# A change to a kernel

A Trainium2 kernel in raw Bass. Each change is traced through the code before it is run; then its result is given, and at the end why.

## The inputs

From the reference program:

~~~python
D_MODEL = 1024
BATCH = 1
SEQ = 512
DEPTH = 2
CTX_LEN = 256
GRID_W = 64
POOL_WINDOWS = (2, 4, 8, 16)
POOL_GROUPS = len(POOL_WINDOWS)
POOL_GROUP_DIM = D_MODEL // 8
POOL_DIM = POOL_GROUPS * POOL_GROUP_DIM
MLA_HEADS = 8
QK_NOPE = 64
QK_ROPE = 32
V_DIM = 64
Q_LORA = D_MODEL // 4
KV_LORA = D_MODEL // 8
QK_DIM = QK_NOPE + QK_ROPE
KV_OFF = POOL_DIM + Q_LORA
MIX_IN = POOL_DIM + Q_LORA + KV_LORA + QK_ROPE
MIX_OUT = POOL_DIM + MLA_HEADS * V_DIM
ROPE_THETA = 10000.0
Q_BLOCK = 128
CONV_WIDTH = 31
N_EXPERTS = 16
EXPERT_FF = D_MODEL
CAPACITY_FACTOR = 2
EPS = 1e-6
N_EVEN = (DEPTH + 1) // 2
N_ODD = DEPTH // 2
kernel_name = "hybrid_pool_mla_conformer_ecmoe_dit"
_drawn_inputs = setup_inputs
def setup_inputs(seed: int = 0) -> dict:
    key = jax.random.key(seed)
    ks = jax.random.split(key, 32)
    nrm = lambda k, shape, s: jax.random.normal(k, shape, jnp.float32) * s
    D, L = D_MODEL, DEPTH
    return {
        "x": nrm(ks[0], (BATCH, SEQ, D), 1.0),
        "c": nrm(ks[1], (BATCH, D), 1.0),
        "ctx": nrm(ks[2], (BATCH, CTX_LEN, D), 1.0),
        "c_ctx": nrm(ks[3], (D,), 1.0),
        "ada_w": nrm(ks[4], (L, D, 6 * D), 0.5 * D ** -0.5),
        "ada_b": nrm(ks[5], (L, 6 * D), 0.02),
        "norm1_g": 1.0 + nrm(ks[6], (L, D), 0.02),
        "norm2_g": 1.0 + nrm(ks[7], (L, D), 0.02),
        "mix_w_in": nrm(ks[8], (N_EVEN, D, MIX_IN), D ** -0.5),
        "pool_w": nrm(ks[9], (N_EVEN, POOL_GROUPS, POOL_GROUP_DIM, POOL_GROUP_DIM), POOL_GROUP_DIM ** -0.5),
        "pool_scale": 1.0 + nrm(ks[10], (N_EVEN, POOL_DIM), 0.1),
        "q_norm_g": 1.0 + nrm(ks[11], (N_EVEN, Q_LORA), 0.02),
        "kv_norm_g": 1.0 + nrm(ks[12], (N_EVEN, KV_LORA), 0.02),
        "w_uq": nrm(ks[13], (N_EVEN, Q_LORA, MLA_HEADS * QK_DIM), Q_LORA ** -0.5),
        "w_ukv": nrm(ks[14], (N_EVEN, KV_LORA, MLA_HEADS * (QK_NOPE + V_DIM)), KV_LORA ** -0.5),
        "mix_w_out": nrm(ks[15], (N_EVEN, MIX_OUT, D), MIX_OUT ** -0.5),
        "conv_w_pw1": nrm(ks[16], (N_ODD, D, 2 * D), D ** -0.5),
        "conv_b_pw1": nrm(ks[17], (N_ODD, 2 * D), 0.02),
        "conv_w_dw": nrm(ks[18], (N_ODD, CONV_WIDTH, D), CONV_WIDTH ** -0.5),
        "conv_b_dw": nrm(ks[19], (N_ODD, D), 0.02),
        "conv_ln_g": 1.0 + nrm(ks[20], (N_ODD, D), 0.02),
        "conv_ln_b": nrm(ks[21], (N_ODD, D), 0.02),
        "conv_w_pw2": nrm(ks[22], (N_ODD, D, D), D ** -0.5),
        "conv_b_pw2": nrm(ks[23], (N_ODD, D), 0.02),
        "router_w": nrm(ks[24], (L, D, N_EXPERTS), D ** -0.5),
        "exp_wg": nrm(ks[25], (L, N_EXPERTS, D, EXPERT_FF), D ** -0.5),
        "exp_wu": nrm(ks[26], (L, N_EXPERTS, D, EXPERT_FF), D ** -0.5),
        "exp_wd": nrm(ks[27], (L, N_EXPERTS, EXPERT_FF, D), EXPERT_FF ** -0.5),
        "final_g": 1.0 + nrm(ks[28], (D,), 0.02),
    }
def setup_inputs(seed=0):
    import zlib
    import numpy as np
    out = dict(_drawn_inputs(seed))
    spreads = {}
    factors = {'ctx': 6.266,
     'c_ctx': 2.984,
     'norm1_g': 8.0,
     'norm2_g': 6.322,
     'q_norm_g': 8.0,
     'kv_norm_g': 8.0,
     'conv_b_pw1': 28.027,
     'conv_b_dw': 26.583,
     'conv_ln_g': 37.239,
     'conv_ln_b': 53.746,
     'conv_b_pw2': 28.82,
     'final_g': 7.479}
    for name, (base, spread) in spreads.items():
        noise = np.random.default_rng([zlib.crc32(name.encode()), seed]).standard_normal(out[name].shape)
        drawn = base * np.exp(spread * noise) if base else spread * noise
        out[name] = __import__('jax').numpy.asarray(drawn.astype(out[name].dtype))
    for name, factor in factors.items():
        out[name] = (out[name] * factor).astype(out[name].dtype)
    return out
~~~

## The kernel

This version passes the check below. Parts that the changes do not touch are left out, as marked.

~~~python
import concourse.bass as bass
import numpy as np
from concourse import mybir
from contextlib import ExitStack
D = 1024
N = 512
NCTX = 256
T = N // 128
CT = NCTX // 128
KT = T + CT
K8 = D // 128
HEADS = 8
# ... lines 13 to 20 left out
EARLY = 4
LATE = HEADS // 2
HOLES = (EARLY + LATE, SECTIONS - 1)
MIDDLE = (EARLY + LATE + 1, EARLY + LATE + 2)
# ... lines 25 to 29 left out
EXPERTS = 16
PAIRS = EXPERTS // 2
# ... lines 32 to 34 left out
SLOTS = 6
# ... lines 36 to 38 left out
WINDOWS = ((0, 98), (98, 98), (196, 98), (294, 75), (369, 98), (467, 45))
# ... lines 40 to 42 left out
def window_tiles(w):
    first, size = WINDOWS[w]
# ... lines 45 to 62 left out
def conv_tables():
# ... lines 64 to 69 left out
        last = np.cos(angle * ((at[:, None] * nyquist) % 128))
        return even, odd, last
    def packed(at):
        even, odd, last = waves(at)
        return even, np.where(freq == 0, last, odd)
    tab = np.zeros((128, TAB_WORDS))
    for i, (w, t) in enumerate(WINDOW_PARTS):
        first, size = WINDOWS[w]
# ... lines 78 to 105 left out
MID_TERMS = (("pwg", (0,), 0, 1), ("pwa", (0,), 1, 3), ("inv", (-1, 1), 3, 5), ("pwg", (1,), 5, 6), ("pwa", (1,), 6, 8))
MID_SUMMED = {(kind, (t + at[0], at[1]) if kind == "inv" else (t, at[0])): (t - 1, k0, k1)
# ... lines 108 to 126 stand in the diff
    return product_and_route("mix")
# ... lines 128 to 155 left out
ITEMS = L0 + MIX + CONV
IN_L1 = len(L0) + len(MIX)
PLACES = {(n >= IN_L1, kind, args): n for n, (kind, args, _) in enumerate(ITEMS)}
def place(layer, kind, *args):
    return PLACES[(layer == 1, kind, args)]
# ... lines 161 to 185 left out
def bank_of(n):
    return BANKS[n]
def drains(engine, through):
    return sum(e == engine for _, _, e in ITEMS[:through + 1])
PLACED = SLOTS + 3
SPARE = {n: n % PLACED - SLOTS for n in range(12 * (PAIRS - 1)) if n % PLACED >= SLOTS}
# ... lines 192 to 204 left out
GRANULE = {name: g for g, name in enumerate(ORDER)}
G_MIXIN, G_MIXOUT, G_PW1, G_PW2 = (GRANULE[(name, 0)] for name in ("mixin", "mixout", "pw1", "pw2"))
MOE_GRANULES = 12 * PAIRS
def by_quarters(j, q):
# ... lines 209 to 215 stand in the diff
    if name == "ada":
        return place(int(i >= 2 * SECTIONS - 2), "ada", i)
    if name == "pw1":
# ... lines 219 to 221 left out
class Chain:
    def __init__(self, eng, sem):
        self.eng, self.sem, self.n = eng, sem, 0
# ... lines 225 to 228 left out
def build(nc, x_in, c_in, ctx_in, cctx_in, ada_w, ada_b, norm1_g, norm2_g, mix_w_in, pool_w, pool_scale,
# ... lines 230 to 236 left out
    with stack:
        def sb(name, shape):
            return stack.enter_context(nc.sbuf_tensor(name, shape, fp32))
        def sem(name):
            return stack.enter_context(nc.semaphore(name))
        ring = sb("ring", [128, SLOTS, SLOT_WORDS])
        x = sb("x", [128, T, D])
        xn = sb("xn", [128, T, D])
        hT = sb("hT", [128, K8, N])
        ident = sb("ident", [128, 128])[:, :]
        ones = sb("ones", [128, 128])
        minus_half = sb("minus_half", [128, 1])
        cond_raw = sb("cond_raw", [128, 2, K8])
        cond = sb("cond", [128, K8, 32])
        ada_bias = sb("ada_bias", [128, 2, 6, K8])
# ... lines 252 to 258 stand in the diff
        ranked_mark = sb("ranked_mark", [128, 1])
        g1_row = sb("g1_row", [128, D])
        g2_row = sb("g2_row", [128, D])
# ... lines 262 to 346 left out
        token_col = cut(PAIRS)
# ... lines 348 to 353 stand in the diff
        take_far = cut(CAP)
        LISTS = 32 + EXPERTS
        assert take_far.offset + CAP <= hot.offset
# ... lines 357 to 376 left out
        xs_rows = xn[:, 0, :]
        gates_dram = [[nc.dram_tensor(f"gates{l}{s}", (D,), fp32, kind="Internal").ap() for s in (2, 5)]
                      for l in range(2)]
        xn_dram = [nc.dram_tensor(f"xn_rows{i}", (N, D), fp32, kind="Internal").ap() for i in range(2)]
# ... lines 381 to 387 stand in the diff
        ctx_arrived = [sem(f"ctx_arrived{t}") for t in range(CT)]
        modulated_v, modulated_s = sem("modulated_v"), sem("modulated_s")
        slot_in = [sem(f"slot_in{q}") for q in range(SLOTS)]
        spare_in = [sem(f"spare_in{i}") for i in range(5)]
        moe_used = sem("moe_used")
        ones_set, cond_ready, filled, drained_v, drained_s = map(
            sem, ("ones_set", "cond_ready", "filled", "drained_v", "drained_s"))
        drained = {"V": drained_v, "S": drained_s}
        v_chain, p_chain = sem("v_chain"), sem("p_chain")
        ssq_ready, rstd_ready, xn_ready, x_updated = map(sem, ("ssq_ready", "rstd_ready", "xn_ready", "x_updated"))
        cols_ready, gates_saved, g1_in, g2_in = map(sem, ("cols_ready", "gates_saved", "g1_in", "g2_in"))
        late_filled, late_rows, late_turned, late_summed, late_added, section_summed = map(
            sem, ("late_filled", "late_rows", "late_turned", "late_summed", "late_added", "section_summed"))
        lat_ssq_ready, lat_rstd_ready = sem("lat_ssq_ready"), sem("lat_rstd_ready")
        q_staged, k_staged, v_staged, q_projected, k_projected, q_nope_done, k_nope_done, q_rope_done = map(
            sem, ("q_staged", "k_staged", "v_staged", "q_projected", "k_projected", "q_nope_done", "k_nope_done",
                  "q_rope_done"))
        max_step, scores_ready, bias_ready, exp_done, recip_done, exp_scaled, pT_ready, pT_drained, o_ready, o_done = map(
            sem, ("max_step", "scores_ready", "bias_ready", "exp_done", "recip_done", "exp_scaled", "pT_ready",
                  "pT_drained", "o_ready", "o_done"))
        odd_keys_set = sem("odd_keys_set")
        aff_exp_done, aff_ready, slots_ready = map(sem, ("aff_exp_done", "aff_ready", "slots_ready"))
        shift_ready, ranked = sem("shift_ready"), sem("ranked")
        xn_saved, iota_set, hot_built, xs_filled, xs_drained_v, xs_drained_s = map(
            sem, ("xn_saved", "iota_set", "hot_built", "xs_filled", "xs_drained_v", "xs_drained_s"))
        rows_in = sem("rows_in")
        silu_done, act_done, aT_filled, aT_drained_v, aT_drained_s, y_done, scat_filled, scat_added = map(
            sem, ("silu_done", "act_done", "aT_filled", "aT_drained_v", "aT_drained_s", "y_done", "scat_filled",
                  "scat_added"))
        tables_in, sig_done, ln_stats_done, ln_rstd_done, ln_ready, bias_in, bias_added = map(
            sem, ("tables_in", "sig_done", "ln_stats_done", "ln_rstd_done", "ln_ready", "bias_in", "bias_added"))
        final_in, out_ready, out_done = sem("final_in"), sem("out_ready"), sem("out_done")
        block = stack.enter_context(nc.Block())
# ... lines 421 to 426 stand in the diff
        def slot(g):
            return ring[:, g % SLOTS, :]
        @block.sync
        def _(sp):
            sp.dma_start(cond_raw[:, 0, :], column(c_in[0, :])).then_inc(cond_in, 16)
            sp.dma_start(cond_raw[:, 1, :], column(cctx_in)).then_inc(cond_in, 16)
            sp.dma_start(ident, small_tab[:, 0:128]).then_inc(consts_in, 16)
            def slot_free(g):
                before = g - SLOTS
# ... lines 436 to 439 left out
                elif ORDER[before][0] == "late":
                    sp.wait_ge(late_filled, 2 * LATE)
                elif ORDER[before][0] == "mid":
                    sp.wait_ge(mid_sum, K8 * (len(MIDDLE) - 1) + K8 // 2 * (ORDER[before][1] + 1))
                elif ORDER[before] in (("ada", 4), ("ada", 5)):
                    sp.wait_ge(early_sum, K8 // 2 * (ORDER[before][1] - 3))
                elif ORDER[before] in (("ada", 6), ("ada", 7)):
                    sp.wait_ge(mix_sum, K8 // 2 * (ORDER[before][1] - 5))
# ... lines 448 to 454 stand in the diff
                    sp.dma_start(dst, src).then_inc(slot_in[g % SLOTS], 16)
            def load_rows(b):
                g = GRANULE[("ada", b)]
                rows = ada_w[0, :, :].rearrange("(p h k) n -> h p k n", h=2, k=4)
# ... lines 459 to 465 left out
            def late_slot(b):
# ... lines 467 to 472 stand in the diff
                          mix_w_in[0, :, :].rearrange("(h p k) n -> h p k n", h=2, k=4)[h, :, :, :])])
# ... lines 474 to 492 left out
            sp.dma_start(ukv, w_ukv[0, :, :]).then_inc(attn_w_in, 16)
# ... lines 494 to 505 stand in the diff
                slot_free(G_LATE + b)
# ... lines 507 to 518 stand in the diff
                width = 4 * D // len(dst)
                for i, part in enumerate(dst):
                    sp.dma_start(part, rows[:, i * width:(i + 1) * width]).then_inc(arrived, 16)
            def spare_free(l, i):
                if i in (0, 2, 3) and l == 0:
                    sp.wait_ge(o_done, HEADS)
# ... lines 525 to 531 stand in the diff
                    sp.wait_ge(xn_saved, 16 * T * (l + 1))
                    sp.wait_ge(x_updated, 8 * l + 8)
                    sp.wait_ge(drained_v, drains("V", place(l, "sel", HOLES[l], 1)))
                    sp.wait_ge(rows_in, 16 * (PAIRS * l + 1))
            def load_spare(l, n, i):
# ... lines 537 to 582 left out
            for h in range(2):
                sp.dma_start(pw1_rows[:, h, :], b_pw1[0, h * D:(h + 1) * D].unsqueeze(0).to_broadcast([128, D]))\
                  .then_inc(tables_in, 16)
# ... lines 586 to 593 stand in the diff
                sp.dma_start(slot(G_MID + b).rearrange("p (k n) -> p k n", k=4), rows[b, :, :, at:at + D])\
                  .then_inc(slot_in[(G_MID + b) % SLOTS], 16)
# ... lines 596 to 601 stand in the diff
                load_middle(1, b)
            for h in range(2):
                g = G_PW2 + h
# ... lines 605 to 615 left out
        def _(pe):
            def wait_granule(g):
                pe.wait_ge(slot_in[g % SLOTS], arrivals(g))
            def transpose(o, i, rows=128):
                return nc.tensor.transpose(o, i, ident[0:rows, 0:rows])
            def drained_through(n, engines="VS"):
                for e in engines:
                    if drains(e, n):
                        pe.wait_ge(drained[e], drains(e, n))
# ... lines 625 to 630 left out
            def section_turn(bank, s):
                for i in range(4):
                    last = transpose(PS[:, bank, 128 * i:128 * (i + 1)], ada_rows[:, s, i::4])
# ... lines 634 to 640 stand in the diff
                bank, before = bank_of(n)
                pe.wait_ge(drained[ITEMS[before][2]], drains(ITEMS[before][2], before))
                wait_granule(G_MIXIN)
                for k in range(4):
                    pe.wait_ge((modulated_v, modulated_s)[k % 2], k // 2 + 1)
                    nc.tensor.matmul(PS[:, bank, :], slot(G_MIXIN)[:, k * MIX_IN + g * 128:k * MIX_IN + (g + 1) * 128],
# ... lines 647 to 653 stand in the diff
                wait_granule(G_MIXOUT + half)
                for k in range(k0, k1):
                    w = slot(G_MIXOUT + half)[:, k * N:(k + 1) * N]
# ... lines 657 to 662 stand in the diff
                return nc.tensor.matmul(PS[0:size, bank, :],
                                        tab[rows, TAB_INV + WIN_ROWS * p:TAB_INV + WIN_ROWS * p + size],
                                        products[rows, 3 * p, :], start=p == 0, stop=p == 1)
# ... lines 666 to 668 left out
            def fill(n):
                l = n >= IN_L1
                kind, args, _ = ITEMS[n]
                bank, before = bank_of(n)
# ... lines 673 to 746 left out
                elif kind == "poolw":
                    g = args[0]
                    pe.wait_ge(pool_rows_in, 16)
                    pe.wait_ge(pooled, 4 - g)
                    last = nc.tensor.matmul(B, pool_rows[:, g, :], diffT[:, g, :], start=True, stop=True)
                elif kind == "value":
                    kt = args[0]
                    drained_through(place(0, "latT", kt - CT if kt >= CT else T + kt), "S")
                    pe.wait_ge(attn_w_in, 16 * 4)
# ... lines 756 to 783 stand in the diff
                        last = transpose(B[0:EXPERTS, i * 128:(i + 1) * 128], aff[:, 2 * args[0] + i, :])
# ... lines 785 to 811 left out
                    pe.wait_ge(drained_v, drains("V", place(1, "pwa", tiles[-1], 1)))
# ... lines 813 to 826 left out
                elif kind == "lnT":
                    w, i = args
                    size = WINDOWS[w][1]
                    pe.wait_ge(ln_ready, w + 1)
                    for q in range(4):
                        k = 4 * i + q
# ... lines 833 to 844 stand in the diff
                if ITEMS[n][:2] in FIRST_HALVES:
                    pool_half(FIRST_HALVES[ITEMS[n][:2]])
                fill(n)
            drained_through(len(L0) - 1)
            S = [PS[:, 2 * b:2 * b + 2, :].rearrange("p a b -> p (a b)") for b in range(2)]
# ... lines 850 to 867 left out
            def score(h, odd, qt):
# ... lines 869 to 951 left out
            mix_part(place(0, "mix", 0, 1), 0, K8 - 1)
            weigh(HEADS - 1, 1)
# ... lines 954 to 965 stand in the diff
                if 12 * j + q == SPARE_WORK:
                    pe.wait_ge(spare_in[3], 16 * (l + 1))
                    rows = spare_work
# ... lines 969 to 971 left out
                elif 12 * j + q in SPARE:
                    i = SPARE[12 * j + q]
                    turns = sum(at == i for at in SPARE.values())
# ... lines 975 to 977 left out
                    rows = spare[i]
                else:
                    n = GRANULE[(f"moe{l}", 12 * j + q)]
                    wait_granule(n)
                    rows = slot(n)
# ... lines 983 to 1021 left out
            def pair(l, j):
                g = j + PAIRS * l
                first, last_pair = j == 0, j == PAIRS - 1
                pe.wait_ge(xs_drained_v, g + 1)
                pe.wait_ge(xs_drained_s, g + 1)
                half_products(l, j, 0, xsT, 0, None if first else g - 1)
                half_products(l, j, 4, xsT, 2, None if first else g - 1)
                if not last_pair:
                    pe.wait_ge(silu_done, 2 * g + 2)
# ... lines 1031 to 1039 stand in the diff
                    scatter_part(g - 1, 7)
                pe.wait_ge(aT_drained_v, g + 1)
# ... lines 1042 to 1051 left out
                for j in range(PAIRS):
                    pair(l, j)
# ... lines 1054 to 1059 stand in the diff
        @block.scalar
        def _(act_e):
            sc = nc.scalar
            def square(m, source, junk):
                sc.activation(junk, source, ACT.Square, accum_out=ssq[:, m:m + 1]).then_inc(ssq_ready, 1)
            def save_rows(l, t):
# ... lines 1066 to 1072 stand in the diff
            def drain(n):
                l = int(n >= IN_L1)
                kind, args, engine = ITEMS[n]
                B = PS[:, bank_of(n)[0], :]
                if engine == "S":
                    act_e.wait_ge(filled, n + 1)
                    if drains("S", n - 1):
                        act_e.wait_ge(drained_s, drains("S", n - 1))
# ... lines 1081 to 1092 left out
                if kind in ("mix", "pw2") and args[1] == 1:
                    t = args[0]
                    act_e.wait_ge(x_updated, 8 * l + 2 * t + 2)
                    m = NORM[("n2", l)] + t
                    if t >= 2:
                        act_e.wait_ge(xn_saved, 16 * (T * l + t - 1))
                    square(m, x[:, t, :], xn[:, t % 2, :])
                    return
                if kind == "logit":
                    t = args[0]
                    act_e.wait_ge(drained_v, drains("V", n))
# ... lines 1104 to 1162 left out
                elif kind in ("hT", "h1T"):
# ... lines 1164 to 1167 left out
                    else:
                        act_e.wait_ge(cols_ready, 1)
                        for i in range(4):
                            k = 4 * half + i
                            last = sc.activation(hT[:, k, t * 128:(t + 1) * 128], B[:, i * 128:(i + 1) * 128],
                                                 ACT.Identity, bias=cols[:, 1, 0, 0, k:k + 1],
# ... lines 1174 to 1179 stand in the diff
                    w, i = args
                    first, size = WINDOWS[w]
# ... lines 1182 to 1185 left out
                last.then_inc(drained_s, 1)
            act_e.wait_ge(cond_in, 32)
# ... lines 1188 to 1199 stand in the diff
            for n in range(len(L0)):
                drain(n)
            S = [PS[:, 2 * b:2 * b + 2, :].rearrange("p a b -> p (a b)") for b in range(2)]
            def queries(h):
# ... lines 1204 to 1206 left out
                sc.activation(qT[0:NOPE, :], PS[0:NOPE, 7, :], ACT.Copy).then_inc(q_nope_done, 1)
# ... lines 1208 to 1293 left out
        def _(dve):
            v = nc.vector
            chain = Chain(dve, v_chain)
            def normalise(m, dst, src):
                dve.wait_ge(rstd_ready, m + 1)
                v.tensor_scalar(dst, src, rstd[:, m:m + 1], None, ALU.mult).then_inc(xn_ready, 1)
# ... lines 1300 to 1308 left out
            def section_sum(n, half, B):
                parts = B.rearrange("p (k i v c) -> p v k i c", k=4, i=4, v=2)[:, :, :, :, 0]
# ... lines 1311 to 1315 left out
            def residual(l, t, half, B):
# ... lines 1317 to 1320 left out
                dve.wait_ge(drained_v, drains("V", place(l, "pw2" if l else "mix", t, half)))
                if l:
                    dve.wait_ge(bias_added, t + 1)
# ... lines 1324 to 1330 stand in the diff
                v.tensor_reduce(shift_sums[:, :], shift_parts[:, :, :].rearrange("p k e -> p e k"), AX.X, ALU.add)\
                 .then_inc(shift_ready, 1)
            def choose(l):
                dve.wait_ge(drained_s, drains("S", place(l, "affT", 0)))
                rounds = CAP // 8
                src = affT[0:LISTS, :]
                for r in range(rounds):
# ... lines 1338 to 1349 left out
                    src = rest
# ... lines 1351 to 1443 left out
            def drain(n):
# ... lines 1445 to 1454 left out
                elif kind == "sel":
# ... lines 1456 to 1464 left out
                    section_bias(s, 1 if s in MIDDLE else 2).then_inc(drained_v, 1)
                    dve.wait_ge(drained_v, drains("V", n))
# ... lines 1467 to 1469 left out
                    return
# ... lines 1471 to 1477 stand in the diff
                        dve.wait_ge(drained_v, drains("V", n))
# ... lines 1479 to 1515 left out
                    last = v.tensor_copy(values[:, args[0], :], B)
# ... lines 1517 to 1524 stand in the diff
                    last = v.tensor_copy(hT[:, 4 * half:4 * half + 4, t * 128:(t + 1) * 128],
# ... lines 1526 to 1540 left out
                elif kind == "logit":
# ... lines 1542 to 1544 left out
                    chain(v.scalar_tensor_tensor(shifted[:, t, :], B[:, 0:EXPERTS], rstd[:, m:m + 1], shift_row[:, :],
                                                 ALU.mult, ALU.add))
# ... lines 1547 to 1560 stand in the diff
                    v.tensor_copy(token_col, B[:, 0:PAIRS])
# ... lines 1562 to 1584 left out
                elif kind == "inv":
                    w, h = args
                    size = WINDOWS[w][1]
# ... lines 1588 to 1602 left out
                        dve.wait_ge(ln_ready, w + 1)
                    return
# ... lines 1605 to 1610 stand in the diff
                drain(n)
                if ITEMS[n][:2] in POOLED:
# ... lines 1613 to 1615 left out
            S = [PS[:, 2 * b:2 * b + 2, :].rearrange("p a b -> p (a b)") for b in range(2)]
# ... lines 1617 to 1744 left out
        def _(pool):
            p = nc.gpsimd
            chain = Chain(pool, p_chain)
# ... lines 1748 to 1781 left out
            def stage_two_heads(j):
# ... lines 1783 to 1787 left out
                if isinstance(j, int):
                    pool.wait_ge(drained_v, drains("V", len(L0) - 1))
                    pool.wait_ge(drained_s, drains("S", len(L0) - 1))
# ... lines 1791 to 1793 left out
            ukv_heads = ukv.rearrange("p (h e) -> p h e", h=HEADS)
            stage_two_heads(0)
            with pool.Fori(1, HEADS // 2, 1) as j:
                stage_two_heads(j)
            def gather_rows(l):
                pool.wait_ge(xn_saved, 16 * T * (l + 1))
                pool.wait_ge(drained_v, drains("V", place(l, "slotT")))
                for j in range(PAIRS):
                    if j >= 1:
                        pool.wait_ge(xs_filled, 2 * (PAIRS * l + j))
                    p.indirect_dma_start(xs_rows, None, xn_dram[l],
                                         bass.IndirectOffsetOnAxis(ap=token_at[:, j:j + 1], axis=0))                     .then_inc(rows_in, 16)
                    if j == 1:
                        pool.wait_ge(moe_used, MOE_GRANULES * l + SPARE_ONCE + 1)
                        p.iota(token_iota, [[1, N]], base=0, channel_multiplier=0, allow_small_or_imprecise_dtypes=True)                         .then_inc(iota_set, 1)
# ... lines 1809 to 1869 left out
    arrays, args = {}, []
# ... lines 1871 to 1877 left out
~~~

## The check

Each version is built for the chip and then run in the instruction-level simulator with its race detector on. The run must end, and the outputs must be finite and agree with the reference within bounds. A version can fail by a data race, a semaphore race, a deadlock, NaN or inf, wrong values, a read of memory that it has not written, or a refusal by the build. The simulator fills memory that was never written with NaN and refuses most reads of bytes that still belong to an earlier tile.

## Change 1, to the kernel above

~~~diff
--- before.py
+++ after.py
@@ -108,19 +108,16 @@
               for t in (1, 2) for kind, at, k0, k1 in MID_TERMS}
 def product_and_route(kind):
     o = [("total", (3,), "V")] if kind == "mix" else []
-    for t in range(T):
+    o += [(kind, (0, 0), "V"), (kind, (0, 1), "V")]
+    for t in range(1, T):
         o += [(kind, (t, 0), "V")]
+        if t == 1:
+            o += [("hT", (0, 0), "S"), ("shift", (), "V")]
         if t == T - 1:
             o += [("affT", (0,), "S")]
-        if t:
-            o += [("hT", (t - 1, 0), "V"), ("hT", (t - 1, 1), "S")]
+        o += [("hT", (t - 1, 1), "V"), ("score", (t - 1,), "S"), ("logit", (t - 1,), "V"), ("hT", (t, 0), "S")]
         o += [(kind, (t, 1), "V")]
-        if t == 1:
-            o += [("shift", (), "V")]
-        if t:
-            o += [("logit", (t - 1,), "V")]
-    o += [("hT", (T - 1, 0), "V"), ("hT", (T - 1, 1), "S"), ("logit", (T - 1,), "V")]
-    o += [("affT", (1,), "V")]
+    o += [("hT", (T - 1, 1), "V"), ("score", (T - 1,), "S"), ("logit", (T - 1,), "V"), ("affT", (1,), "V")]
     ada, sel = (conditioning(HOLES[kind == "pw2"])[i:i + 2] for i in (0, 2))
     return o + ada + [("slotT", (), "V")] + sel
 def mix_items():
@@ -209,7 +206,7 @@
     return (j == 0 and q < 2) or j == PAIRS - 1
 G_LATE, G_MID = (GRANULE[(name, 0)] for name in ("late", "mid"))
 def arrivals(g):
-    turns = {"late": LATE, "mid": len(MIDDLE)}
+    turns = {"late": LATE, "mid": len(MIDDLE), "pw1": 2}
     return 16 * sum(turns.get(ORDER[n][0], 1) for n in range(g % SLOTS, g + 1, SLOTS))
 def last_use(g):
     name, i = ORDER[g]
@@ -252,7 +249,8 @@
         ng = sb("ng", [128, 2, 2, K8])
         cols = sb("cols", [128, 2, 6, 2, K8])
         amp = sb("amp", [128, 2, 2, 2, K8])
-        router = sb("router", [128, 2, K8, EXPERTS])
+        router = sb("router", [128, K8, 32])
+        expert_sum = sb("expert_sum", [128, EXPERTS])
         shift_parts = sb("shift_parts", [128, K8, EXPERTS])
         shift_sums = sb("shift_sums", [128, EXPERTS])
         shift_row = sb("shift_row", [128, EXPERTS])
@@ -348,6 +346,7 @@
         cut = carver(0)
         affT = cut(N // 2)
         left = [cut(N // 2), cut(N // 2)]
+        scores_t = left[0].rearrange("p (a n) -> p a n", a=2)
         best = cut(CAP)
         far_best = cut(CAP)
         far_token = cut(CAP)
@@ -381,7 +380,7 @@
         PS = stack.enter_context(nc.psum_tensor("PS", [128, 8, N], fp32))
         first_bias_in = sem("first_bias_in")
         edges_in, pads_set, pooled = map(sem, ("edges_in", "pads_set", "pooled"))
-        pool_rows_in, early_sum, mix_sum, mid_sum = map(sem, ("pool_rows_in", "early_sum", "mix_sum", "mid_sum"))
+        pool_rows_in, router_in, early_sum, mix_sum, mid_sum = map(sem, ("pool_rows_in", "router_in", "early_sum", "mix_sum", "mid_sum"))
         cond_in, consts_in, params_in, small_in, attn_w_in = map(
             sem, ("cond_in", "consts_in", "params_in", "small_in", "attn_w_in"))
         x_arrived = [sem(f"x_arrived{t}") for t in range(T)]
@@ -421,6 +420,10 @@
         NORM = {("n1", 0): 0, "ctx": 4, ("n2", 0): 6, ("n1", 1): 10, ("n2", 1): 14, "final": 18}
         def column(v):
             return v.rearrange("(p k) -> p k", k=K8)
+        def channels(v):
+            return v.rearrange("(h p i) -> p h i", h=2, i=4)
+        def halves(v):
+            return v.rearrange("p (h i) -> p h i", h=2)
         def half_column(rows, k):
             at = D // 2 * (k // 4)
             return rows[:, at + k % 4:at + D // 2:4]
@@ -448,7 +451,6 @@
                 else:
                     sp.wait_ge(filled, last_use(before) + 1)
             def load(g, parts):
-                assert len(parts) == 1
                 if g >= SLOTS:
                     slot_free(g)
                 for dst, src in parts:
@@ -467,6 +469,10 @@
                 return slot(G_LATE + b).rearrange("p (k n) -> p k n", k=K8)
             for t in range(T):
                 sp.dma_start(x[:, t, :], x_in[0, t * 128:(t + 1) * 128, :]).then_inc(x_arrived[t], 16)
+            def load_router(l):
+                rows = router_w[l, :, :].rearrange("(h p i) e -> h p i e", h=2, i=4)
+                for h in range(2):
+                    sp.dma_start(router[:, 4 * h:4 * h + 4, 0:EXPERTS], rows[h]).then_inc(router_in, 16)
             def load_mixin(h):
                 g = G_MIXIN + h
                 load(g, [(slot(g)[:, 0:4 * MIX_IN].rearrange("p (k n) -> p k n", k=4),
@@ -494,12 +500,13 @@
             load_rows(4)
             load_rows(5)
             sp.dma_start(pool_rows, pool_w[0, :, :, :].rearrange("g p n -> p g n")).then_inc(pool_rows_in, 16)
-            sp.dma_start(ng[:, 0, 1, :], column(norm2_g[0, :])).then_inc(small_in, 16)
+            sp.dma_start(halves(ng[:, 0, 1, :]), channels(norm2_g[0, :])).then_inc(small_in, 16)
             for i in range(2):
-                sp.dma_start(ng[:, 1, i, :], column((norm1_g, norm2_g)[i][1, :])).then_inc(small_in, 16)
-            sp.dma_start(ada_bias[:, 1, :, :], ada_b[1, :].rearrange("(s p k) -> p s k", s=6, k=K8)).then_inc(small_in, 16)
-            for l in range(2):
-                sp.dma_start(router[:, l, :, :], router_w[l, :, :].rearrange("(p k) e -> p k e", k=K8))                  .then_inc(small_in, 16)
+                sp.dma_start(halves(ng[:, 1, i, :]), channels((norm1_g, norm2_g)[i][1, :])).then_inc(small_in, 16)
+            for s in range(6):
+                sp.dma_start(halves(ada_bias[:, 1, s, :]), channels(ada_b[1, s * D:(s + 1) * D])).then_inc(small_in, 16)
+            sp.wait_ge(ones_set, 3)
+            load_router(0)
             load_rows(6)
             load_rows(7)
             for b in range(2):
@@ -507,12 +514,12 @@
                 sp.dma_start(late_slot(b), ada_blocks(0)[EARLY, b, :, :, :]).then_inc(slot_in[(G_LATE + b) % SLOTS], 16)
             def load_granule(l, j, q, dst, arrived):
                 w = (exp_wg, exp_wu, exp_wd)[q // 4]
-                src = w[l, :, :, :].rearrange("(g e) (p k) n -> g p e (k n)", e=2, k=K8)
+                src = w[l, :, :, :].rearrange("(g e) (h p i) n -> g p e h (i n)", e=2, h=2, i=4)
                 if by_quarters(j, q):
                     sp.dma_start(dst.rearrange("p (e n) -> p e n", e=2),
-                                 src[j, :, :, 2 * D * (q % 4):2 * D * (q % 4 + 1)]).then_inc(arrived, 16)
+                                 src[j, :, :, q % 4 // 2, 2 * D * (q % 2):2 * D * (q % 2 + 1)]).then_inc(arrived, 16)
                     return
-                rows = src[j, :, q % 2, 4 * D * (q // 2 % 2):4 * D * (q // 2 % 2 + 1)]
+                rows = src[j, :, q % 2, q // 2 % 2, :]
                 if not isinstance(dst, tuple):
                     sp.dma_start(dst, rows).then_inc(arrived, 16)
                     return
@@ -525,7 +532,7 @@
                 elif i == 0:
                     sp.wait_ge(drained_v, drains("V", place(1, "inv", len(WINDOWS) - 1, 1)))
                 elif i == 1:
-                    sp.wait_ge(filled, place(l, "logit", T - 1) + 1)
+                    sp.wait_ge(filled, place(l, "score", T - 1) + 1)
                 elif i in (2, 3):
                     sp.wait_ge(filled, place(1, "lnT", len(WINDOWS) - 1, 1) + 1)
                 else:
@@ -586,8 +593,9 @@
             sp.dma_start(dwb_row, b_dw[0, :].unsqueeze(0).to_broadcast([128, D])).then_inc(tables_in, 16)
             for q in range(4):
                 g = G_PW1 + q
-                src = pw1[0, :, :].rearrange("(p k) (h n c) -> h n p k c", k=K8, h=2, n=2)
-                load(g, [(slot(g).rearrange("p (k c) -> p k c", k=K8), src[1 - q % 2, q // 2, :, :, :])])
+                src = pw1[0, :, :].rearrange("(a p i) (h n c) -> h n a p i c", a=2, i=4, h=2, n=2)
+                load(g, [(slot(g).rearrange("p (a i c) -> a p i c", a=2, i=4)[a], src[1 - q % 2, q // 2, a, :, :, :])
+                         for a in range(2)])
             def load_middle(i, b):
                 rows = ada_w[1, :, :].rearrange("(p h k) n -> h p k n", h=2, k=4)
                 at = (MIDDLE[i] - SECTIONS // 2) * D
@@ -596,6 +604,7 @@
             for b in range(2):
                 slot_free(G_MID + b)
                 load_middle(0, b)
+            load_router(1)
             sp.dma_start(bias_row, b_pw2[0, :].unsqueeze(0).to_broadcast([128, D])).then_inc(bias_in, 16)
             for b in range(2):
                 sp.wait_ge(mid_sum, K8 // 2 * (b + 1))
@@ -634,7 +643,7 @@
                 return last
             def channel_totals(rows):
                 for k in range(K8):
-                    last = nc.tensor.matmul(PS[:, 7, k:k + 1], rows[:, k::K8], ones[:, 0:1], start=True, stop=True)
+                    last = nc.tensor.matmul(PS[:, 7, k:k + 1], half_column(rows, k), ones[:, 0:1], start=True, stop=True)
                 return last
             def pool_half(g):
                 n = place(0, "zpool", g)
@@ -647,7 +656,7 @@
                                      hT[:, k, :], start=k == 0, stop=False)
             def ada_turn(bank, half, rows=ada_rows[:, :, :].rearrange("p a b -> p (a b)")):
                 for k in range(4):
-                    last = transpose(PS[:, bank, 128 * k:128 * (k + 1)], rows[:, 4 * half + k::K8])
+                    last = transpose(PS[:, bank, 128 * k:128 * (k + 1)], half_column(rows, 4 * half + k))
                 return last
             def mix_part(n, k0, k1):
                 t, half = ITEMS[n][1]
@@ -657,6 +666,22 @@
                     last = nc.tensor.matmul(PS[:, bank_of(n)[0], :], catT[:, k, t * 128:(t + 1) * 128], w,
                                             start=k == 0, stop=k == K8 - 1)
                 return last
+            def pw2_part(n, k0, k1):
+                t, half = ITEMS[n][1]
+                wait_granule(G_PW2 + half)
+                ends = [w for w, (first, size) in enumerate(WINDOWS) if first < (t + 1) * 128]
+                pe.wait_ge(drained_s, drains("S", place(1, "lnT", ends[-1], 1)))
+                for k in range(k0, k1):
+                    w = slot(G_PW2 + half)[:, k * N:(k + 1) * N]
+                    last = nc.tensor.matmul(PS[:, bank_of(n)[0], :], hT[:, k, t * 128:(t + 1) * 128], w,
+                                            start=k == 0, stop=k == K8 - 1)
+                return last
+            def first_part(n):
+                l = int(n >= IN_L1)
+                p = place(l, "pw2" if l else "mix", ITEMS[n][1][0] + 1, 1)
+                e, before = ITEMS[bank_of(p)[1]][2], bank_of(p)[1]
+                pe.wait_ge(drained[e], drains(e, before))
+                (pw2_part if l else mix_part)(p, 0, K8 // 2)
             def window_back(w, h, p, bank):
                 size = WINDOWS[w][1]
                 rows = slice(FREQS * h, FREQS * (h + 1))
@@ -756,28 +781,34 @@
                     w = ukv.rearrange("p (h e) -> p h e", h=HEADS)[:, :, NOPE:NOPE + VD]
                     last = nc.tensor.matmul(B, kvT[:, kt * 128:(kt + 1) * 128], w, start=True, stop=True)
                 elif kind == "mix":
-                    if args[0]:
-                        mix_part(n, 0, K8 - 1)
-                    pe.wait_ge(o_done, HEADS)
-                    last = mix_part(n, K8 - 1, K8)
+                    t, half = args
+                    if t == 0:
+                        pe.wait_ge(o_done, HEADS)
+                    last = mix_part(n, K8 - 1 if t == 0 else K8 // 2 if half else 0, K8)
                 elif kind in ("hT", "h1T"):
                     t, half = args
                     if kind == "hT":
-                        pe.wait_ge(x_updated, 8 * l + 2 * t + 2)
+                        pe.wait_ge(x_updated, 8 * l + 2 * t + half + 1)
                     else:
                         pe.wait_ge(xn_ready, NORM[("n1", 1)] + t + 1)
                     rows = x if kind == "hT" else xn
                     for i in range(4):
-                        last = transpose(B[:, i * 128:(i + 1) * 128], rows[:, t, 4 * half + i::K8])
+                        last = transpose(B[:, i * 128:(i + 1) * 128], half_column(rows[:, t, :], 4 * half + i))
                 elif kind == "shift":
                     pe.wait_ge(shift_ready, 1 + l)
                     last = nc.tensor.matmul(B[:, 0:EXPERTS], ones[:, :], shift_sums[:, :], start=True, stop=True)
+                elif kind == "score":
+                    t = args[0]
+                    for k in range(K8):
+                        if k % 4 == 0:
+                            e = "SV"[k // 4]
+                            pe.wait_ge(drained[e], drains(e, place(l, "hT", t, k // 4)))
+                        last = nc.tensor.matmul(B[32 * (k % 4):32 * (k % 4) + 32, 0:128], router[:, k, :],
+                                                hT[:, k, t * 128:(t + 1) * 128], start=k < 4, stop=k >= 4)
                 elif kind == "logit":
                     t = args[0]
-                    drained_through(place(l, "hT", t, 1))
-                    for k in range(K8):
-                        last = nc.tensor.matmul(B[:, 0:EXPERTS], hT[:, k, t * 128:(t + 1) * 128],
-                                                router[:, int(l), k, :], start=k == 0, stop=k == K8 - 1)
+                    pe.wait_ge(drained_s, drains("S", place(l, "score", t)))
+                    last = nc.tensor.matmul(B[:, 0:EXPERTS], scores_t[:, t % 2, :], expert_sum[:, :], start=True, stop=True)
                 elif kind == "affT":
                     pe.wait_ge(aff_ready, T * l + 2 * args[0] + 2)
                     for i in range(2):
@@ -833,12 +864,7 @@
                         last = transpose(B[:, 128 * q:128 * q + size], y_win[0:size, w % 2, 128 * k:128 * (k + 1)], size)
                 elif kind == "pw2":
                     t, half = args
-                    wait_granule(G_PW2 + half)
-                    ends = [w for w, (first, size) in enumerate(WINDOWS) if first < (t + 1) * 128]
-                    pe.wait_ge(drained_s, drains("S", place(1, "lnT", ends[-1], 1)))
-                    for k in range(K8):
-                        w = slot(G_PW2 + half)[:, k * N:(k + 1) * N]
-                        last = nc.tensor.matmul(B, hT[:, k, t * 128:(t + 1) * 128], w, start=k == 0, stop=k == K8 - 1)
+                    last = pw2_part(n, K8 // 2 if half and t else 0, K8)
                 last.then_inc(filled, 1)
             pe.wait_ge(ones_set, 2)
             for n in range(len(L0)):
@@ -954,12 +980,14 @@
             pe.wait_ge(pT_drained, UNITS)
             pe.wait_ge(o_done, HEADS)
             for n in range(len(L0), IN_L1):
+                if ITEMS[n][0] == "logit" and ITEMS[n][1][0] < T - 1:
+                    first_part(n)
                 fill(n)
             def turn_rows(l, j):
                 g = j + PAIRS * l
                 pe.wait_ge(rows_in, 16 * (PAIRS * l + j + 1))
                 for k in range(K8):
-                    last = transpose(PS[:, k // 4, (k % 4) * 128:(k % 4 + 1) * 128], xs_rows[:, k::K8])
+                    last = transpose(PS[:, k // 4, (k % 4) * 128:(k % 4 + 1) * 128], half_column(xs_rows, k))
                     if k % 4 == 3:
                         last.then_inc(xs_filled, 1)
             def arrived(l, j, q):
@@ -1031,9 +1059,10 @@
                     turn_rows(l, j + 1)
                 if not first:
                     scatter_part(g - 1, 6)
-                pe.wait_ge(act_done, 2 * g + 2)
                 for k in range(K8):
-                    last = transpose(PS[:, 2 + k // 4, (k % 4) * 128:(k % 4 + 1) * 128], act[:, k::K8])
+                    if k % 4 == 0:
+                        pe.wait_ge(act_done, 2 * g + k // 4 + 1)
+                    last = transpose(PS[:, 2 + k // 4, (k % 4) * 128:(k % 4 + 1) * 128], half_column(act, k))
                     if k % 4 == 3:
                         last.then_inc(aT_filled, 1)
                 if not first:
@@ -1054,6 +1083,8 @@
             drained_through(IN_L1 - 1)
             mixture(0)
             for n in range(IN_L1, len(ITEMS)):
+                if ITEMS[n][0] == "logit" and ITEMS[n][1][0] < T - 1:
+                    first_part(n)
                 fill(n)
             drained_through(len(ITEMS) - 1)
             mixture(1)
@@ -1066,7 +1097,7 @@
                 act_e.wait_ge(xn_ready, NORM[("n2", l)] + t + 1)
                 act_e.dma_start(xn_dram[l][t * 128:(t + 1) * 128, :], xn[:, t % 2, :]).then_inc(xn_saved, 16)
             def save_gate(l, s):
-                act_e.dma_start(column(gates_dram[l][s // 3]), cols[:, l, s, 0, :]).then_inc(gates_saved, 16)
+                act_e.dma_start(channels(gates_dram[l][s // 3]), halves(cols[:, l, s, 0, :])).then_inc(gates_saved, 16)
             def load_gate(l, saved):
                 act_e.wait_ge(gates_saved, 16 * saved)
                 act_e.dma_start(g1_row[:, :], gates_dram[l][0].unsqueeze(0).to_broadcast([128, D])).then_inc(g1_in, 16)
@@ -1174,6 +1205,8 @@
                                                  scale=amp[:, 1, 0, 0, k:k + 1])
                 elif kind == "affT":
                     last = sc.activation(affT[0:EXPERTS, :], B[0:EXPERTS, 0:N // 2], ACT.Copy)
+                elif kind == "score":
+                    last = sc.activation(scores_t[:, args[0] % 2, :], B[:, 0:128], ACT.Copy)
                 elif kind == "spec":
                     last = sc.activation(spectra[:, args[0], :], B, ACT.Copy)
                 elif kind == "lnT":
@@ -1188,12 +1221,11 @@
             for v in range(2):
                 sc.activation(cond[:, :, 16 * v:16 * v + 16], cond_raw[:, v, :].unsqueeze(2).to_broadcast([128, K8, 16]),
                               ACT.Silu).then_inc(cond_ready, 1)
-            halves = [v.rearrange("(h p i) -> p h i", h=2, i=4)
-                      for v in (ada_b[0, 0:D], ada_b[0, D:2 * D], norm1_g[0, :])]
-            for dst, v in zip((ada_bias[:, 0, 0, :], ada_bias[:, 0, 1, :], ng[:, 0, 0, :]), halves):
-                act_e.dma_start(dst.rearrange("p (h i) -> p h i", h=2), v).then_inc(first_bias_in, 16)
-            act_e.dma_start(ada_bias[:, 0, 2:6, :], ada_b[0, 2 * D:6 * D].rearrange("(s p k) -> p s k", s=4, k=K8))\
-                 .then_inc(small_in, 16)
+            for dst, v in ((ada_bias[:, 0, 0, :], ada_b[0, 0:D]), (ada_bias[:, 0, 1, :], ada_b[0, D:2 * D]),
+                           (ng[:, 0, 0, :], norm1_g[0, :])):
+                act_e.dma_start(halves(dst), channels(v)).then_inc(first_bias_in, 16)
+            for s in range(2, 6):
+                act_e.dma_start(halves(ada_bias[:, 0, s, :]), channels(ada_b[0, s * D:(s + 1) * D])).then_inc(small_in, 16)
             for t in range(T):
                 act_e.wait_ge(x_arrived[t], 16)
                 square(t, x[:, t, :], xn[:, t, :])
@@ -1324,7 +1356,8 @@
                 v.tensor_tensor(x[:, t, half * N:(half + 1) * N], x[:, t, half * N:(half + 1) * N], tmp, ALU.add)\
                  .then_inc(x_updated, 1)
             def fold_router(l):
-                r = router[:, l, :, :]
+                dve.wait_ge(router_in, 32 * (l + 1))
+                r = router[:, :, 0:EXPERTS]
                 chain(v.tensor_tensor(shift_parts[:, :, :], r, cols[:, l, 3, 0, :].unsqueeze(2).to_broadcast([128, K8, EXPERTS]),
                                       ALU.mult))
                 v.tensor_tensor(r, r, amp[:, l, 1, 0, :].unsqueeze(2).to_broadcast([128, K8, EXPERTS]), ALU.mult)
@@ -1471,7 +1504,7 @@
                 elif kind == "total":
                     s = args[0]
                     if s == 2:
-                        dve.wait_ge(small_in, 16 * 7)
+                        dve.wait_ge(small_in, 16 * 13)
                     v.tensor_tensor(section_cols(s)[:, 0, :], B[:, 0:K8], bias_flat[:, s * K8:(s + 1) * K8], ALU.add)\
                      .then_inc(drained_v, 1)
                     if s == 3:
@@ -1517,8 +1550,6 @@
                 elif kind in ("mix", "pw2"):
                     t, half = args
                     residual(l, t, half, B)
-                    if half and t == 0:
-                        normalise(NORM[("n2", l)], xn[:, 0, :], x[:, 0, :])
                     return
                 elif kind == "hT":
                     t, half = args
@@ -1547,14 +1578,11 @@
                     chain(v.reduce_max(aff_cols[:, 0, t:t + 1], shifted[:, t, :], AX.X))
                     v.tensor_scalar(shifted[:, t, :], shifted[:, t, :], aff_cols[:, 0, t:t + 1], None, ALU.subtract)\
                      .then_inc(drained_v, 1)
-                    if t < T - 2:
-                        normalise(m + 1, xn[:, (t + 1) % 2, :], x[:, t + 1, :])
                     dve.wait_ge(aff_exp_done, T * l + t + 1)
                     chain(v.reciprocal(aff_cols[:, 2, t:t + 1], aff_cols[:, 1, t:t + 1]))
                     v.tensor_scalar(aff[:, t, :], shifted[:, t, :], aff_cols[:, 2, t:t + 1], None, ALU.mult)\
                      .then_inc(aff_ready, 1)
-                    if t == T - 1:
-                        normalise(m, xn[:, t % 2, :], x[:, t, :])
+                    normalise(m, xn[:, t % 2, :], x[:, t, :])
                     return
                 elif kind == "slotT":
                     v.tensor_copy(token_at[:, :], B[:, 0:PAIRS])
@@ -1605,6 +1633,11 @@
                 last.then_inc(drained_v, 1)
             v.memset(ones[:, :], 1.0).then_inc(ones_set, 1)
             v.memset(minus_half[:, :], -0.5).then_inc(ones_set, 1)
+            v.memset(router[:, :, :], 0.0).then_inc(ones_set, 1)
+            dve.wait_ge(consts_in, 16)
+            chain(v.tensor_tensor(expert_sum[:, :], ident[:, 0:EXPERTS], ident[:, 32:32 + EXPERTS], ALU.add))
+            for g in (64, 96):
+                chain(v.tensor_tensor(expert_sum[:, :], expert_sum[:, :], ident[:, g:g + EXPERTS], ALU.add))
             for t in range(T):
                 normalise(t, xn[:, t, :], x[:, t, :])
             for n in range(len(L0)):
~~~

### Trace

1. The hunks in order.
 - `product_and_route`: new item order, new `score` items on S, engines of `hT` halves swapped, `shift` earlier.
 - `arrivals`: `pw1` counts two DMAs per granule.
 - `router` becomes `[128, K8, 32]`, shared by both layers; `expert_sum` is new, 64 bytes per partition.
 - `scores_t` is a view of `left[0]`.
 - `router_in` is a new semaphore; `channels` and `halves` are helpers.
 - Parameters, `pw1`, expert weights, gates and transposes move to the channel order `(h p i)`.
 - `load_router` is called twice; spare 1 waits for `score`.
 - PE: `pw2_part`, `first_part`, split `mix`/`pw2`, `hT` on half of x, `score`, `logit`, and `act_done` by halves.
 - Scalar: `score` drain, `small_in` DMAs.
 - DVE: `router_in` wait, `small_in` count 13, `normalise` moved, router memset, `expert_sum`.

2. Item order. For t=1 the items are `(1,0)`, `hT(0,0)`S, `shift`, `hT(0,1)`V, `score(0)`S, `logit(0)`V, `hT(1,0)`S, `(1,1)`V. For t=3: `(3,0)`, `affT(0)`, `hT(2,1)`, `score(2)`, `logit(2)`, `hT(3,0)`, `(3,1)`; then `hT(3,1)`, `score(3)`, `logit(3)`, `affT(1)`. `affT(0)` needs `aff_ready` at T*l+2, which `logit(1)` supplies in the t=2 round.

3. Does `hT(1,0)` overwrite data that `pw2(1,1)` still needs? `hT` drains into `hT[:, 0:4, 128:256]`, and `pw2(1,1)` reads the same token columns. `first_part` runs before the fill of `logit(0)` with p = `(1,1)` and reads k 0 to 3. The fill of `(1,1)` then uses `K8 // 2 if half and t else 0`, so k 4 to 7, which `hT(1,0)` does not touch. Scalar's write waits for `filled` of `hT(1,0)`, which follows the `first_part` matmuls on PE, and matmuls complete in order. The last trip is `logit(2)` with p = `(3,1)`; `logit(3)` is excluded by `< T - 1`. `hT(1,1)` comes after `(1,1)`. For t=0 both halves of `pw2` run whole. Covered.

4. The `mix` counterpart: t=0 finishes with k=7 after the attention code's early parts (`mix_part(place(0, "mix", 0, 1), 0, K8 - 1)` is printed, the other is left out). `(1,0)` does 0 to 7, `(1,1)` does 0 to 3 and then 4 to 7, so start falls at k=0 and stop at k=7 once each.

5. The bank of p between `first_part` and its fill: two items, `logit(t)` and `hT(t+1,0)`, are filled in between. `first_part` waits for the drain of the previous owner `bank_of(p)[1]`. Were that owner `logit(t)` or `hT(t+1,0)`, PE would wait for itself. The `BANKS` table is left out; nothing printed puts two of three neighbouring items on one bank. This remains unseen.

6. `hT(t,0)` waits `8 * l + 2 * t + half + 1`. Residuals increment `x_updated` in DVE order, (0,0) giving 1, (0,1) 2, (1,0) 3. `hT(1,0)` waits 3, and `half_column(rows, i)` reads columns 0 to 511 only, exactly half 0. Residual `(1,1)` writes 512 to 1023, without overlap. For `hT(3,1)` the value is 8, the last.

7. `score` in PSUM. k=0..3 write partitions 0, 32, 64, 96 with start, k=4..7 add. The Trainium skill's PSUM page says a starting matmul clears bits for the bank by the quadrants it writes, and that different column tiles may use one bank at once. Each quadrant has its own first matmul, so no group clears another. M is 32, so each quadrant is full, and scalar's copy of `B[:, 0:128]` reads only written words.

8. The arithmetic of the sum. `expert_sum` is ident columns 0:16 + 32:48 + 64:80 + 96:112, so 1 where p mod 32 equals e below 16. `scores_t` holds expert on partition 32q+e, token on the free axis; as stationary operand it gives tokens by experts, summed over four q. Rows e = 16 to 31 are products with zeros from the memset, finite. `dve.wait_ge(consts_in, 16)` covers the identity load; other increments of `consts_in`, if any, are in left-out lines.

9. `router` lifetime. The memset raises `ones_set` to 3 and `sp.wait_ge(ones_set, 3)` precedes the first DMA. `router_in` gains 32 per load; `fold_router(0)` waits 32, `fold_router(1)` 64. `shift_ready` comes from the reduce behind the in-place multiply on DVE, and PE takes it in `shift`, which precedes `score(0)`. Can `load_router(1)` overwrite rows still being used? It sits on SP after the `pw1` loads and `slot_free(G_MID + b)`, whose slots held later granules; those waits rest on PE work issued after layer 0's scores, although the exact lines are left out. Can it arrive too late? Sections 9 and 10 (`MIDDLE`) feed layer 1's shift and scale, and section 10 is loaded by `load_middle(1, b)` after `load_router(1)`. No cycle appears.

10. `scores_t` in `left[0]`. Scalar's `score(t)` reuses half t%2; `logit(t-2)` read it earlier on PE, and scalar waits for `filled`. `logit` waits `drained_s` of its score. `choose` writes `left` only after DVE's drain of `affT(1)`, filled after `logit(3)`. Which earlier buffers share that carved region is left out; the write now comes sooner than `choose`, and this is the least certain access.

11. `normalise` moved. Formerly t=0 ran at `(0,1)`, 1 and 2 in the preceding logits, 3 in `logit(3)` after `aff_exp_done`. Now each t runs in its own logit, so `xn_ready` keeps its order. Would scalar stall? For t=3 the old code already normalised after the exponential, so a uniform save after the exponential fits; the save call is left out. Scalar's junk square for t≥2 waits `16 * (T * l + t - 1)`, meaning row t-2 saved, and `logit(t-2)` lies before `(t,1)` in the list.

12. Counts. `small_in`: SP gives 1+2+6 = 9, scalar 4, total 13, matching `16 * 13`. `pw1`: two DMAs per granule, matching `"pw1": 2`; each fills `k = 4a+i`. The one-part assert in `load` is removed.

13. Channel order. Channel = 512h + 4p + i, k = 4h+i. Norms, biases, gates, router, `pw1` rows, expert rows and `half_column` transposes agree. Quarters: q%4=3 gives h=1, i=2 and 3, thus k=6,7 as before. `cond` keeps `(p k)` together with `ada_w` as `(p h k)`, the contraction side, consistent. `act` halves: k below 4 reads columns 0:512 after the first `act_done`; that the first increment belongs to those columns lies in unseen code, though half-width banks suit it.

14. Spare 1 waits for `score(T-1)`, now the last reader of `hT`; `logit` no longer reads it. `score` waits S for k=0 and V for k=4, matching the drains' engines. Operands are fp32, on SBUF for PE inputs, and legal.

15. Weighing. No printed line leads to a fault. The riskiest new access is `hT(t,0)` overwriting half of the columns that `pw2(t,1)` uses; it closes with `first_part` plus `K8 // 2 if half and t else 0`. Residual risk: the carved region under `scores_t`, the banks, and the save order. The forecast is a pass, and if not, a data race in the carved region or a deadlock.

Verdict before the run: it passes the check (chance of passing: 77 in 100).

### Result

The version was refused by the build.

~~~text
AssertionError: Cannot rearrange SBTensorHandle or PSumTensorHandle across different partitions
  line 1908, in kernel: build(nc, *args)
  line 432, in build: @block.sync
  line 597, in _: load(g, [(slot(g).rearrange("p (a i c) -> a p i c", a=2, i=4)[a], src[1 - q % 2, q // 2, a, :, :, :])
~~~

## Trying a fix

The build stops at line 597, inside the sync block opened at line 432. The message refuses a rearrange of an on-chip tensor across partitions. There `slot(g)` is `ring[:, g % SLOTS, :]`, whose dim 0 is the 128 partitions. The new pattern `"p (a i c) -> a p i c"` puts `a`, a split of the free words, in front of `p`; the later index `[a]` cannot help, because the rearrange itself is refused. The rewritten `pw1` load set this off. A repair must keep `p` first and choose `a` behind it, leaving the block of 4 * 512 words that each DMA fills unchanged. The other new on-chip rearranges, in `halves` and `scores_t`, keep `p` first; `channels`, `load_router` and the `src` patterns reorder DRAM only, so one place needs mending.

~~~diff
--- before.py
+++ after.py
@@ -595,5 +595,5 @@
                 g = G_PW1 + q
                 src = pw1[0, :, :].rearrange("(a p i) (h n c) -> h n a p i c", a=2, i=4, h=2, n=2)
-                load(g, [(slot(g).rearrange("p (a i c) -> a p i c", a=2, i=4)[a], src[1 - q % 2, q // 2, a, :, :, :])
+                load(g, [(slot(g).rearrange("p (a i c) -> p a i c", a=2, i=4)[:, a, :, :], src[1 - q % 2, q // 2, a, :, :, :])
                          for a in range(2)])
             def load_middle(i, b):
~~~

Destination and source both become 128 by 4 by 512, and the two DMAs per granule still fill k = 4a + i and match the count in `arrivals`. No space or semaphore count changes. The refusal hid everything built later and the whole run, so the unseen banks behind `first_part`, the carved bytes under `scores_t` and the place of the row save remain open risks. The printed order supports them, so a pass is likelier than not. Chance of passing: 80 in 100.

The patched version failed with a semaphore race.

~~~text
SemaphoreRace: Activation (I-5432) waits for semaphore $181 xn_saved >= 16, which can be met by Activation (I-5414) (incremented it to 16) and also by Activation (I-5426) (incremented it to 32): on hardware the wait may pass after either.
~~~

### A second try, on top of the first

The first cause was right: the refusal is gone, and a fault it hid shows. The scalar drain of half 1 of residual t waits for `xn_saved` at 16 * (T * l + t - 1) before its junk `square` overwrites `xn[:, t % 2, :]`; for l = 0, t = 2 that is the message's 16. The reordered `product_and_route` puts `logit(t - 1)` ahead of item (t, 1), where formerly only `logit(t - 2)` had passed. So rows 0 and 1 are likely both issued by `save_rows` (the call is left out) as I-5414 and I-5426. Neither DMA is ordered after the other or after the wait, so 16 names neither and row 0 may still be read. The wait has to count every save issued before it: t rows in this layer.

~~~diff
--- before.py
+++ after.py
@@ -1127,5 +1127,5 @@
                     m = NORM[("n2", l)] + t
                     if t >= 2:
-                        act_e.wait_ge(xn_saved, 16 * (T * l + t - 1))
+                        act_e.wait_ge(xn_saved, 16 * (T * l + t))
                     square(m, x[:, t, :], xn[:, t % 2, :])
                     return
~~~

The waits become 32 and 48 in layer 0, 96 and 112 in layer 1, each the full sum of saves issued so far; the next save comes after the wait on the same engine. The message shows row 1 issued before the wait; row 2 before (3, 1) rests on the left-out call being uniform, else a deadlock follows. Later races, notably in the region under `scores_t`, may still be hidden, but a pass is likelier. Chance of passing: 77 in 100.

The patched version passed the check.

The run confirms both repairs together, in the check and not on a chip. The patch cures the faults. Its wait also covers row t-1, which the reuse of `xn[:, t % 2, :]` does not need, so the junk `square` cannot overlap that save; a semaphore per row parity would avoid this. The first forecast's "The printed order supports them" was false for the row save. The second try guessed at the left-out save call, so which rows the two increments of the message belong to is inferred. Its "has to count every save issued before it" holds here because the two saves share one semaphore and neither is ordered after the other.

## Why change 1 failed

The deciding rule, that a rearrange of an SBUF tensor may not move its partition axis, comes from the message. The Trainium skill's SBUF page supports it: an operand's partitions come from dim 0 alone, and later dims step along the partition. The bytes finally addressed would have been ordinary; only the intermediate view is refused. Before the change, the `pw1` load used `slot(g).rearrange("p (k c) -> p k c", k=K8)`, with `p` first.

The second fault has a rule of its own. The Trainium skill's DMA page says that completion is not FIFO per issuing engine, and that two DMAs in flight on one semaphore can fill a count between them. Where DMAs share a semaphore, an increment of theirs that a wait does not count is safe only when it is ordered after the wait or after the increments counted. The old item order most likely gave the first of these: `logit(t - 1)` came after item (t, 1), and so did the save of row t-1 if it is issued in that item's drain, which is left out.

On a chip. The build refuses this version, so no program exists and nothing reaches a chip.

The trace in hindsight. Step 12 visited the place and missed it. It says `pw1` makes "two DMAs per granule" and "each fills `k = 4a+i`": words and arrivals were checked, and that the destination view can be formed was assumed. Step 14 then calls operands legal after naming only "PE inputs". Step 15's "No printed line leads to a fault" is false, because the `load(g, ...)` line for `pw1` is printed in the diff.

The printed code gave the warning. The other new SBUF destinations keep the partition axis first: `halves` is `"p (h i) -> p h i"`, and the router uses `router[:, 4 * h:4 * h + 4, 0:EXPERTS]`.

Step 11 is wrong about the wait `16 * (T * l + t - 1)`, which it reads as "row t-2 saved". It notes that `logit(t-2)` lies before (t, 1), but not that step 2's order puts `logit(t-1)` there too. A second save could therefore be in flight at the wait, and the message of the first repaired run names two increments that can meet it. The patched version waits for both.

The scores kept in `left[0]`, which step 10 calls "the least certain access", passed the check unchanged.

To carry over. When a change splits one SBUF load into several by a new `rearrange` of the destination, check that the partition axis stays first in every intermediate view, not only after the indexing. When it also reorders work, recount each wait on a semaphore that several DMAs share: it must cover every DMA issued before the wait whose increment is not ordered after the increments counted.
